# Weight ring deepened from three slots to four, raw and low-part weight buffers sharing storage, and modulation-row ring and FFN loop bounds re-cut to match

A Trainium2 kernel in raw Bass, reviewed for correctness before it was run.

## The reference

~~~python
import jax, jax.numpy as jnp
from jax import lax
import numpy as np
D_MODEL = 1024
BATCH = 1
SEQ = 128
DEPTH = 2
DEC_BATCH = 1
DEC_SEQ = 256
PAST_LEN = 128
GRID_W = 64
N_HEADS = 8
N_KV_HEADS = 2
HEAD_DIM = 64
GQA_GROUP = N_HEADS // N_KV_HEADS
AXIS_ROPE_DIM = HEAD_DIM // 2
ROPE_THETA = 10000.0
Q_BLOCK = 128
ATT_Q = N_HEADS * HEAD_DIM
ATT_KV = N_KV_HEADS * HEAD_DIM
CONV_CH = 512
CONV_K = 31
FOURIER_GROUPS = 4
FOURIER_GROUP_CH = 128
FOURIER_CH = FOURIER_GROUPS * FOURIER_GROUP_CH
SGU_GROUPS = 4
SGU_GROUP_CH = 128
SGU_CH = SGU_GROUPS * SGU_GROUP_CH
CHUNK = 128
FFN_DIM = 2816
N_SUBLAYERS = 3
N_MOD = 3 * N_SUBLAYERS
EVEN_IN = ATT_Q + 2 * ATT_KV + 2 * CONV_CH
EVEN_OUT = ATT_Q + CONV_CH
ODD_IN = FOURIER_CH + 2 * SGU_CH
ODD_OUT = FOURIER_CH + SGU_CH
N_EVEN = (DEPTH + 1) // 2
N_ODD = DEPTH // 2
RMS_EPS = 1e-6
LN_EPS = 1e-5
kernel_name = 'hybrid_diffusion_prefix_trunk_step'
def rms_norm(x, g):
    xf = x.astype(jnp.float32)
    y = xf * lax.rsqrt(jnp.mean(xf * xf, axis=-1, keepdims=True) + RMS_EPS)
    return (y * g.astype(jnp.float32)).astype(x.dtype)
def layer_norm(x, g, b):
    xf = x.astype(jnp.float32)
    mu = jnp.mean(xf, axis=-1, keepdims=True)
    xc = xf - mu
    var = jnp.mean(xc * xc, axis=-1, keepdims=True)
    return (xc * lax.rsqrt(var + LN_EPS) * g.astype(jnp.float32) + b.astype(jnp.float32)).astype(x.dtype)
def adaln(cond, w, b):
    return (jax.nn.silu(cond) @ w + b).reshape(cond.shape[0], N_MOD, D_MODEL)
def modulate(x, g, shift, scale):
    return rms_norm(x, g) * (1 + scale) + shift
def swiglu(h, w_in, w_out):
    gate, up = jnp.split(h @ w_in, 2, axis=-1)
    return (jax.nn.silu(gate) * up) @ w_out
def rope_tables(rows):
    t = jnp.arange(rows * GRID_W)
    row = (t // GRID_W).astype(jnp.float32)
    col = (t % GRID_W).astype(jnp.float32)
    inv_freq = 1.0 / (ROPE_THETA ** (jnp.arange(0, AXIS_ROPE_DIM, 2, dtype=jnp.float32) / AXIS_ROPE_DIM))
    ang = jnp.concatenate([row[:, None] * inv_freq, col[:, None] * inv_freq], axis=-1)
    return jnp.cos(ang), jnp.sin(ang)
def apply_rope(x, cos, sin):
    xf = x.astype(jnp.float32).reshape(*x.shape[:-1], HEAD_DIM // 2, 2)
    x0, x1 = xf[..., 0], xf[..., 1]
    cs = cos[None, :, None, :]
    sn = sin[None, :, None, :]
    out = jnp.stack([x0 * cs - x1 * sn, x0 * sn + x1 * cs], axis=-1)
    return out.reshape(x.shape).astype(x.dtype)
def block_attention(q, k, v):
    bsz, lq = q.shape[0], q.shape[1]
    nb = lq // Q_BLOCK
    qb = q.reshape(bsz, nb, Q_BLOCK, N_KV_HEADS, GQA_GROUP, HEAD_DIM).swapaxes(0, 1)
    scale = HEAD_DIM ** -0.5
    def one_block(qblk):
        s = jnp.einsum('bqkgd,bskd->bkgqs', qblk, k).astype(jnp.float32) * scale
        p = jax.nn.softmax(s, axis=-1).astype(v.dtype)
        return jnp.einsum('bkgqs,bskd->bqkgd', p, v)
    out = lax.map(one_block, qb)
    return out.swapaxes(0, 1).reshape(bsz, lq, ATT_Q)
def depthwise_conv(x, w, b):
    y = lax.conv_general_dilated(
        x, w[:, None, :], window_strides=(1,), padding=[(CONV_K // 2, CONV_K // 2)],
        dimension_numbers=('NWC', 'WIO', 'NWC'), feature_group_count=x.shape[-1])
    return y + b
def even_mixer(h, w_in, w_out, q_g, k_g, conv_w, conv_b, cn_g, cn_b, rope, ctx_kv):
    bsz, length, _ = h.shape
    q, k, v, a = jnp.split(h @ w_in, [ATT_Q, ATT_Q + ATT_KV, ATT_Q + 2 * ATT_KV], axis=-1)
    q = rms_norm(q.reshape(bsz, length, N_HEADS, HEAD_DIM), q_g)
    k = rms_norm(k.reshape(bsz, length, N_KV_HEADS, HEAD_DIM), k_g)
    v = v.reshape(bsz, length, N_KV_HEADS, HEAD_DIM)
    if ctx_kv is None:
        own_kv = (k, v)
        attn = block_attention(q, k, v)
    else:
        cos, sin = rope
        ck, cv = ctx_kv
        attn = block_attention(apply_rope(q, cos, sin),
                               jnp.concatenate([ck, apply_rope(k, cos, sin)], axis=1),
                               jnp.concatenate([cv, v], axis=1))
        own_kv = None
    glu = a[..., :CONV_CH] * jax.nn.sigmoid(a[..., CONV_CH:])
    conv = jax.nn.silu(layer_norm(depthwise_conv(glu, conv_w, conv_b), cn_g, cn_b))
    return jnp.concatenate([attn, conv], axis=-1) @ w_out, own_kv
def odd_mixer(h, w_in, w_out, sn_g, sn_b, w_s, b_s):
    bsz, length, _ = h.shape
    f, u, v = jnp.split(h @ w_in, [FOURIER_CH, FOURIER_CH + SGU_CH], axis=-1)
    f = f.reshape(bsz, length, FOURIER_GROUPS, FOURIER_GROUP_CH).astype(jnp.float32)
    four = jnp.fft.fft2(f, axes=(1, 3), norm='ortho').real.astype(h.dtype).reshape(bsz, length, FOURIER_CH)
    v = layer_norm(v, sn_g, sn_b).reshape(bsz, length // CHUNK, CHUNK, SGU_GROUPS, SGU_GROUP_CH)
    v = jnp.einsum('gpq,bnqgc->bnpgc', w_s, v) + jnp.swapaxes(b_s, 0, 1)[:, :, None]
    sgu = u * v.reshape(bsz, length, SGU_CH)
    return jnp.concatenate([four, sgu], axis=-1) @ w_out, None
def macaron_layer(x, mod, norm_g, ffn_in, ffn_out, mixer):
    m = mod[:, :, None, :]
    x = x + 0.5 * m[:, 2] * swiglu(modulate(x, norm_g[0], m[:, 0], m[:, 1]), ffn_in[0], ffn_out[0])
    mixed, own_kv = mixer(modulate(x, norm_g[1], m[:, 3], m[:, 4]))
    x = x + m[:, 5] * mixed
    x = x + 0.5 * m[:, 8] * swiglu(modulate(x, norm_g[2], m[:, 6], m[:, 7]), ffn_in[1], ffn_out[1])
    return x, own_kv
def run_stream(x, cond, rope, ctx_k, ctx_v, w_mod, b_mod, norm_g, ffn_w_in, ffn_w_out,
               ev_w_in, ev_w_out, q_norm_g, k_norm_g, conv_w, conv_b, conv_norm_g, conv_norm_b,
               od_w_in, od_w_out, sgu_norm_g, sgu_norm_b, sgu_w, sgu_b):
    ks, vs = [], []
    for layer in range(DEPTH):
        mod = adaln(cond, w_mod[layer], b_mod[layer])
        j = layer // 2
        if layer % 2 == 0:
            ctx_kv = None if ctx_k is None else (ctx_k[:, j], ctx_v[:, j])
            def mixer(h):
                return even_mixer(h, ev_w_in[j], ev_w_out[j], q_norm_g[j], k_norm_g[j], conv_w[j],
                                  conv_b[j], conv_norm_g[j], conv_norm_b[j], rope, ctx_kv)
        else:
            def mixer(h):
                return odd_mixer(h, od_w_in[j], od_w_out[j], sgu_norm_g[j], sgu_norm_b[j],
                                 sgu_w[j], sgu_b[j])
        x, own_kv = macaron_layer(x, mod, norm_g[layer], ffn_w_in[layer], ffn_w_out[layer], mixer)
        if own_kv is not None:
            ks.append(own_kv[0])
            vs.append(own_kv[1])
    return x, ks, vs
def setup_inputs(seed: int = 0) -> dict:
    key = jax.random.key(seed)
    ks = jax.random.split(key, 25)
    def nrm(k, shape, s):
        return jax.random.normal(k, shape, jnp.float32) * s
    return {
        'x_prompt': nrm(ks[0], (BATCH, SEQ, D_MODEL), 1.0),
        'x_sample': nrm(ks[1], (DEC_BATCH, DEC_SEQ, D_MODEL), 1.0),
        'cache_k': nrm(ks[2], (DEC_BATCH, N_EVEN, PAST_LEN, N_KV_HEADS, HEAD_DIM), 1.0),
        'cache_v': nrm(ks[3], (DEC_BATCH, N_EVEN, PAST_LEN, N_KV_HEADS, HEAD_DIM), 1.0),
        'c': nrm(ks[4], (DEC_BATCH, D_MODEL), 1.0),
        'c_ctx': nrm(ks[5], (D_MODEL,), 1.0),
        'w_mod': nrm(ks[6], (DEPTH, D_MODEL, N_MOD * D_MODEL), 0.3 * D_MODEL ** -0.5),
        'b_mod': nrm(ks[7], (DEPTH, N_MOD * D_MODEL), 0.01),
        'norm_g': 1.0 + nrm(ks[8], (DEPTH, N_SUBLAYERS, D_MODEL), 0.05),
        'ffn_w_in': nrm(ks[9], (DEPTH, 2, D_MODEL, 2 * FFN_DIM), D_MODEL ** -0.5),
        'ffn_w_out': nrm(ks[10], (DEPTH, 2, FFN_DIM, D_MODEL), FFN_DIM ** -0.5),
        'ev_w_in': nrm(ks[11], (N_EVEN, D_MODEL, EVEN_IN), D_MODEL ** -0.5),
        'ev_w_out': nrm(ks[12], (N_EVEN, EVEN_OUT, D_MODEL), EVEN_OUT ** -0.5),
        'q_norm_g': 1.0 + nrm(ks[13], (N_EVEN, HEAD_DIM), 0.05),
        'k_norm_g': 1.0 + nrm(ks[14], (N_EVEN, HEAD_DIM), 0.05),
        'conv_w': nrm(ks[15], (N_EVEN, CONV_K, CONV_CH), CONV_K ** -0.5),
        'conv_b': nrm(ks[16], (N_EVEN, CONV_CH), 0.01),
        'conv_norm_g': 1.0 + nrm(ks[17], (N_EVEN, CONV_CH), 0.05),
        'conv_norm_b': nrm(ks[18], (N_EVEN, CONV_CH), 0.01),
        'od_w_in': nrm(ks[19], (N_ODD, D_MODEL, ODD_IN), D_MODEL ** -0.5),
        'od_w_out': nrm(ks[20], (N_ODD, ODD_OUT, D_MODEL), ODD_OUT ** -0.5),
        'sgu_norm_g': 1.0 + nrm(ks[21], (N_ODD, SGU_CH), 0.05),
        'sgu_norm_b': nrm(ks[22], (N_ODD, SGU_CH), 0.01),
        'sgu_w': nrm(ks[23], (N_ODD, SGU_GROUPS, CHUNK, CHUNK), CHUNK ** -0.5),
        'sgu_b': 1.0 + nrm(ks[24], (N_ODD, SGU_GROUPS, CHUNK), 0.01),
    }
def reference(x_prompt, x_sample, cache_k, cache_v, c, c_ctx, w_mod, b_mod, norm_g, ffn_w_in,
              ffn_w_out, ev_w_in, ev_w_out, q_norm_g, k_norm_g, conv_w, conv_b, conv_norm_g,
              conv_norm_b, od_w_in, od_w_out, sgu_norm_g, sgu_norm_b, sgu_w, sgu_b):
    weights = (w_mod, b_mod, norm_g, ffn_w_in, ffn_w_out, ev_w_in, ev_w_out, q_norm_g, k_norm_g,
               conv_w, conv_b, conv_norm_g, conv_norm_b, od_w_in, od_w_out, sgu_norm_g,
               sgu_norm_b, sgu_w, sgu_b)
    y_prompt, ctx_ks, ctx_vs = run_stream(x_prompt, c_ctx[None, :], None, None, None, *weights)
    new_cache_k = jnp.stack(ctx_ks, axis=1)
    new_cache_v = jnp.stack(ctx_vs, axis=1)
    rows = x_sample.shape[1] // GRID_W
    rope = rope_tables(rows)
    y_sample, _, _ = run_stream(x_sample, c, rope, cache_k, cache_v, *weights)
    return (y_prompt, y_sample, new_cache_k, new_cache_v)
_drawn_inputs = setup_inputs
def setup_inputs(seed=0):
    import zlib
    import numpy as np
    out = dict(_drawn_inputs(seed))
    spreads = {}
    factors = {'cache_k': 8.0,
     'cache_v': 8.0,
     'b_mod': 3.836,
     'q_norm_g': 8.0,
     'conv_b': 8.0,
     'conv_norm_g': 8.0,
     'conv_norm_b': 8.0,
     'sgu_norm_g': 8.0,
     'sgu_norm_b': 8.0,
     'sgu_b': 8.0}
    for name, (base, spread) in spreads.items():
        noise = np.random.default_rng([zlib.crc32(name.encode()), seed]).standard_normal(out[name].shape)
        drawn = base * np.exp(spread * noise) if base else spread * noise
        out[name] = __import__('jax').numpy.asarray(drawn.astype(out[name].dtype))
    for name, factor in factors.items():
        out[name] = (out[name] * factor).astype(out[name].dtype)
    return out
~~~

## The kernel before

This version passed the check below.

Parts that the change does not touch are left out, as marked.

~~~python
from contextlib import ExitStack
import numpy as np
import concourse.bass as bass
import concourse.mybir as mybir
FP32 = mybir.dt.float32
F32R = mybir.dt.float32r
ALU = mybir.AluOpType
ACT = mybir.ActivationFunctionType
AX = mybir.AxisListType
P = 128
D_MODEL, CTX, LAT, PAST = 1024, 128, 256, 128
TOK = CTX + LAT
TT = TOK // P
SEGS = [(0, 0, CTX), (1, CTX, TOK)]
KT = D_MODEL // P
FFN = 2816
FT = FFN // P
HEADS, KV_HEADS, HD = 8, 2, 64
QT = HEADS * HD // P
GRID_W, THETA = 64, 10000.0
CONV_CH, CONV_K = 512, 31
CT = CONV_CH // P
PADW = CONV_K // 2
PAD_AT = [PADW, 2 * PADW + CTX]
PAD_N = 3 * PADW + TOK
CONV_N = PAD_N - (CONV_K - 1)
CONV_AT = [0, CTX + PADW]
N_MOD = 9
N_SUB = 6
MODT = N_MOD * KT
RMS_EPS, LN_EPS = 1e-6, 1e-5
EARLY_TAPS = 3
POOL_TILES, TAP_BUFS = [0, 3], 2
DVE_TILES = [1, 2]
RING = 3
MRING = 3
UNIT = 2048
HALF = UNIT // 2
FFN_OUT_UNITS = FT // 2
FFN_UNITS = FT + FFN_OUT_UNITS
M0_UNITS, M1_UNITS = 11, 10
_sizes = [FFN_UNITS, M0_UNITS, FFN_UNITS, FFN_UNITS, M1_UNITS, FFN_UNITS]
UNIT0 = [sum(_sizes[:i]) for i in range(6)]
UNITS = sum(_sizes)
PAIR = 2 * P
PAIR_TILES = 2
GROUPS_FIRST = 3
LOOPS = (FT - 1) // RING
FIRST_TILES = MRING * GROUPS_FIRST * PAIR_TILES
MOD_TILES = 2 * MODT - FIRST_TILES
TILES_BEFORE = {0: 3, 2: 0, 3: 0, 5: 2}
TILE_LOOPS = {0: LOOPS, 2: LOOPS, 3: LOOPS, 5: 2}
TILES_OUT = {0: [3, 3] + [2] * 8, 2: [2] + [1] * 9, 3: [3] + [2] * 8 + [0], 5: [0] * 10}
TILE0, _t = {}, 0
for _s in (0, 2, 3, 5):
    TILE0[_s] = _t
    _t += TILES_BEFORE[_s] + MRING * TILE_LOOPS[_s] + sum(TILES_OUT[_s])
assert _t == MOD_TILES and MRING == RING
LAYER_PAIRS = MODT // PAIR_TILES
FFN_OF = {0: (0, 0), 2: (0, 1), 3: (1, 0), 5: (1, 1)}
COND_ROWS = 32
COND_AT = 2 * (MRING - 1)
A_BMOD, A_NORM_G, A_ROWS = 0, MODT, MODT + N_SUB * KT
B_BMOD, B_CONV_B = 0, MODT
B_CN_G, B_CN_B, B_SN_G, B_SN_B = (B_CONV_B + CT * i for i in range(1, 5))
B_QG = B_CONV_B + 5 * CT
B_KG, B_ROWS = B_QG + 1, B_QG + 2
R_SWAP, R_COS, R_SIN, R_N = 0, P, P + LAT, P + 2 * LAT
F_CH, F_LAT, F_CTX, F_N = 0, 2 * P, 2 * P + 4 * LAT, 2 * P + 4 * LAT + 2 * P
def shape_constants():
# ... lines 71 to 78 left out
    sin = np.repeat(np.sin(ang), 2, axis=1).T * np.tile([-1.0, 1.0], half)[:, None]
    rope = np.concatenate([swap, np.tile(cos, (2, 1)), np.tile(sin, (2, 1))], axis=1)
# ... lines 81 to 88 left out
def weight_units(ffn_w_in, ffn_w_out, ev_w_in, ev_w_out, od_w_in, od_w_out):
# ... lines 90 to 112 left out
    for j, (kt0, d0) in enumerate(((0, 4), (0, 0), (4, 0), (4, 4))):
        out_block(UNIT0[4] + 6 + j, od_w_out[0], kt0, d0)
    return units.reshape(UNITS, P, UNIT)
def modulation_pairs(w_mod):
    n = MRING * GROUPS_FIRST
    w = w_mod[0, :, 0:n * PAIR].reshape(KT, P, n, PAIR).transpose(2, 1, 0, 3)
    return np.ascontiguousarray(w, dtype=np.float32).reshape(n, P, UNIT)
def modulation_rows(w_mod):
    w = w_mod.transpose(0, 2, 1).reshape(2 * MODT, P, D_MODEL)[FIRST_TILES:]
    return np.ascontiguousarray(w, dtype=np.float32)
def build(nc, x_prompt, x_sample, cache_k, cache_v, c, c_ctx, b_mod, norm_g,
          q_norm_g, k_norm_g, conv_w, conv_b, conv_norm_g, conv_norm_b,
          sgu_norm_g, sgu_norm_b, sgu_w, sgu_b, k_ident, k_rope, k_fourier, w_units, w_pairs, w_rows,
          y_prompt, y_sample, new_cache_k, new_cache_v):
    ctx = ExitStack()
    with ctx:
        def sb(name, shape, dt=FP32, stack=ctx):
            return stack.enter_context(nc.sbuf_tensor(name, shape, dt))
        def sem(name):
            return ctx.enter_context(nc.semaphore(name))
        w_raw = sb("w_raw", [P, RING, UNIT])
        w_hi = sb("w_hi", [P, RING, UNIT], F32R)
        w_lo = sb("w_lo", [P, RING, UNIT], F32R)
        m_raw = sb("m_raw", [P, MRING, UNIT])
        x = sb("x", [P, KT, TOK])
        a_hi = sb("a_hi", [P, KT, TOK], F32R)
        a_lo = sb("a_lo", [P, KT, TOK], F32R)
        ident = sb("ident", [P, P])
        ones = sb("ones", [P, P])
        ones_mean = sb("ones_mean", [P, P])
        vec_a = sb("vec_a", [P, A_ROWS])
        vec_b = sb("vec_b", [P, B_ROWS])
        conv_wt = sb("conv_wt", [P, CT, CONV_K])
        cond = sb("cond", [P, KT, COND_AT + COND_ROWS])
        mod_pick = sb("mod_pick", [P, 2 * MRING])
        mod_part = sb("mod_part", [P, PAIR])
        mod_cols = sb("mod_cols", [P, 2 * MODT, 2])
        m_shift = sb("m_shift", [P, N_SUB, KT, 2])
        m_scale = sb("m_scale", [P, N_SUB, KT, 2])
# ... lines 152 to 202 left out
        fourier = sb("fourier", [P, F_N], stack=r)
        ws_nat = sb("ws_nat", [P, CT, P], stack=r)
        ws_t = sb("ws_t", [P, CT, P], stack=r)
        bs = sb("bs", [P, CT, P], stack=r)
        r.close()
        ps = ctx.enter_context(nc.psum_tensor("ps", [P, 8, 512], FP32))
        raw_in = [sem(f"raw_in{i}") for i in range(RING)]
        hi_done = sem("hi_done")
        lo_done = sem("lo_done")
        unit_done = sem("unit_done")
        mod_in = [sem(f"mod_in{i}") for i in range(MRING)]
        mod_used = sem("mod_used")
        tile_in = [sem(f"tile_in{i}") for i in range(MRING)]
        half_used, tile_used = sem("half_used"), sem("tile_used")
        rows_in, silu_rows = sem("rows_in"), sem("silu_rows")
        part_copied = sem("part_copied")
        cols_done = sem("cols_done")
        cols_copied = sem("cols_copied")
        const_in, cond_in, x_in = sem("const_in"), sem("cond_in"), sem("x_in")
        cond_t = sem("cond_t")
        vectors_in = sem("vectors_in")
        setup = sem("setup")
        pick_ready = sem("pick_ready")
        rows_t, rows_c = sem("rows_t"), sem("rows_c")
        cond_ready = sem("cond_ready")
# ... lines 228 to 254 left out
        ln_added = sem("ln_added")
        o_in, o_copied, o_t, o_tc, o_z_done, o_z_copied, o_sgu, o_bias, o_four = (
            sem(n) for n in ("o_in", "o_copied", "o_t", "o_tc", "o_z_done", "o_z_copied", "o_sgu", "o_bias",
                             "o_four"))
        block = ctx.enter_context(nc.Block())
        def slot(u):
            return u % RING
        def probs(m):
            return e_sig if m % 2 else prob
        def conv_sum():
            return rot[:].rearrange("p a b -> p (a b)")[:, 0:CONV_N]
        def mod_rows(b):
            return m_raw[:, b, 0:D_MODEL]
        def cond_row(cnd):
            return m_raw[:, cnd, D_MODEL:UNIT]
        def row_products():
            return m_raw[:, 2, D_MODEL:UNIT]
        @block.sync
        def _(sp):
            def load_unit(u, i=0):
                sp.wait_ge(lo_done, u + 1 + RING * i)
                sp.dma_start(w_raw[:, slot(u), :].unsqueeze(1),
                             w_units[bass.ds(u + i * RING, 1)].rearrange("u p n -> p u n")).then_inc(raw_in[slot(u)], 16)
            def load_pair(group, b, i=0):
                sp.wait_ge(mod_used, MRING * group + b + 1 + MRING * i)
                sp.dma_start(m_raw[:, b, :].unsqueeze(1),
                             w_pairs[bass.ds(MRING * group + b + i * MRING, 1)].rearrange("u p n -> p u n")
                             ).then_inc(mod_in[b], 16)
            def load_tile(n, i=0):
                if n >= MRING:
                    sp.wait_ge(tile_used, n - MRING + 1 + MRING * i)
                sp.dma_start(mod_rows(n % MRING).unsqueeze(1),
                             w_rows[bass.ds(n + MRING * i, 1)].rearrange("t p n -> p t n")).then_inc(tile_in[n % MRING], 16)
            def load_ffn(s):
                u0, n = UNIT0[s], TILE0[s]
                if s == 0:
                    for pair in range(MRING, MRING * GROUPS_FIRST):
                        if pair == MRING * GROUPS_FIRST - 2:
                            load_unit(u0)
                        load_pair(pair // MRING, pair % MRING)
                else:
                    load_unit(u0)
                load_unit(u0 + 1)
                load_unit(u0 + 2)
                if s == 0:
                    sp.wait_ge(mod_used, MRING * (GROUPS_FIRST + 1))
                    for cnd, src in enumerate((c_ctx.unsqueeze(0), c)):
                        sp.dma_start(cond_row(cnd), src.to_broadcast([P, D_MODEL])).then_inc(rows_in, 16)
                for _ in range(TILES_BEFORE[s]):
                    load_tile(n)
                    n += 1
                done = 0
                for rounds, with_tiles in ((TILE_LOOPS[s], True), (LOOPS - TILE_LOOPS[s], False)):
                    if rounds:
                        with sp.Fori(0, rounds) as i:
                            for b in range(RING):
                                load_unit(u0 + 3 + RING * done + b, i)
                                if with_tiles:
                                    load_tile(n + b, i)
                        done += rounds
                n += MRING * TILE_LOOPS[s]
                for j, tiles in enumerate(TILES_OUT[s]):
                    if j < FFN_OUT_UNITS - 2:
                        load_unit(u0 + FT + 2 + j)
                    for _ in range(tiles):
                        load_tile(n)
                        n += 1
            sp.dma_start(ident[:], k_ident).then_inc(const_in, 16)
            sp.dma_start(cond_rows[0:KT, :], c_ctx.rearrange("(r n) -> r n", n=P)).then_inc(cond_in, 16)
            sp.dma_start(cond_rows[KT:2 * KT, :], c[0].rearrange("(r n) -> r n", n=P)).then_inc(cond_in, 16)
            for b in range(MRING):
                load_pair(0, b)
            sp.dma_start(x_nat[:, 0, :], x_prompt[0]).then_inc(x_in, 16)
            sp.dma_start(x_nat[:, 1:TT, :], x_sample[0].rearrange("(a p) n -> p a n", p=P)).then_inc(x_in, 16)
            load_ffn(0)
            u = UNIT0[1]
            for n in range(5):
                load_unit(u + n)
            sp.wait_ge(a_ready, 2 * KT)
            sp.wait_ge(unit_done, RING + UNIT0[1])
            for dst, src in ((rope[:], k_rope), (ck_nat[:], cache_k[0, 0].rearrange("t g d -> t (g d)")),
                             (v_nat[:, TT, :], cache_v[0, 0].rearrange("t g d -> t (g d)"))):
                sp.dma_start(dst, src).then_inc(e_in, 16)
            for n in range(5, M0_UNITS):
                load_unit(u + n)
# ... lines 340 to 342 left out
            for j in range(M1_UNITS):
                load_unit(u + j)
                if j == 3:
                    sp.wait_ge(a_ready, 5 * KT)
                    sp.wait_ge(unit_done, RING + u)
                    for dst, src in ((fourier[:], k_fourier), (ws_nat[:], sgu_w[0].rearrange("g p q -> p g q"))):
                        sp.dma_start(dst, src).then_inc(o_in, 16)
                    for g in range(CT):
                        sp.dma_start(bs[:, g, :], sgu_b[0, g:g + 1, :].to_broadcast([P, P])).then_inc(o_in, 16)
            load_ffn(5)
            for tt in range(TT):
                sp.wait_ge(out_c, tt + 1)
                dst = y_prompt[0] if tt == 0 else y_sample[0, (tt - 1) * P:tt * P, :]
                sp.dma_start(dst, x_nat[:, tt, :]).then_inc(out_done, 16)
            sp.wait_ge(out_done, 16 * TT)
            sp.wait_ge(cache_out, 32)
        @block.gpsimd
        def _(pool):
# ... lines 361 to 363 left out
            def add_squares(n):
                for d in range(1, ADDED):
# ... lines 366 to 368 left out
                    first = n_sq[:, 0, :] if d == 1 else n_acc[:]
                    nc.gpsimd.tensor_tensor(n_acc[:], first, n_sq[:, d, :], ALU.add).then_inc(acc_done, 1)
            add_squares(0)
            add_squares(1)
            pool.wait_ge(unit_done, RING + UNIT0[1])
            pool.wait_ge(a_ready, 2 * KT)
            nc.gpsimd.memset(padded[:], 0.0).then_inc(e_zero, 1)
# ... lines 376 to 411 left out
        def _(act):
# ... lines 413 to 431 left out
            def split(u, i=0):
                act.wait_ge(raw_in[slot(u)], 16 * (u // RING + 1) + 16 * i)
                act.wait_ge(unit_done, u + 1 + RING * i)
                nc.scalar.activation(w_hi[:, slot(u), :], w_raw[:, slot(u), :], ACT.Copy).then_inc(hi_done, 1)
            def preload(n, func):
                nc.scalar.activation(warm[:, n:n + 1], ones[:, 0:1], func)
# ... lines 438 to 444 left out
            def norm(n):
                for d in range(KT):
                    for cnd, lo, hi in SEGS:
                        act.wait_ge(full_done, 2 * (KT * n + d) + cnd + 1)
                        nc.scalar.activation(a_hi[:, d, lo:hi], n_full[:, d, lo:hi], ACT.Identity,
                                             bias=m_shift[:, n, d, cnd:cnd + 1]).then_inc(a_hi_done, 1)
            def ffn(s):
                u0, f = UNIT0[s], FFN_AT[s]
                def step(t, b, i):
                    split(u0 + t + 2, i)
                    act.wait_ge(unit_done, RING + u0 + t + 1 + RING * i)
                    act.wait_ge(h_ready, FT * f + t + 1 + RING * i)
                    nc.scalar.activation(glu[:, 0, :], ps[:, 2 * b, 0:TOK], ACT.Silu).then_inc(silu_done, 1)
                    act.wait_ge(prod_done, RING + FT * f + t + 1 + RING * i)
                    nc.scalar.activation(h_hi[:, bass.ds(t + RING * i, 1), :], glu[:],
                                         ACT.Copy).then_inc(h_hi_done, 1)
                step(0, 0, 0)
                with act.Fori(0, LOOPS) as i:
                    for b in range(RING):
                        step(1 + b, (1 + b) % RING, i)
                split(u0 + FT + 2)
                ahead = min(FFN_UNITS - FT - 2, UNITS - (u0 + FT + 3))
                with act.Fori(0, ahead // RING) as i:
                    for b in range(RING):
                        split(u0 + FT + 3 + b, i)
                for b in range(ahead // RING * RING, ahead):
                    split(u0 + FT + 3 + b)
                if s < 5:
                    split(u0 + FFN_UNITS + 1)
            norm_stats(0)
            for v in range(2):
                act.wait_ge(rows_t, v + 1)
# ... lines 477 to 484 left out
            for cnd in range(2):
                nc.scalar.activation(cond_row(cnd), cond_row(cnd), ACT.Silu).then_inc(silu_rows, 1)
            ffn(0)
            norm_stats(1)
            norm(1)
            u = UNIT0[1]
            def sigmoid(n, j):
                act.wait_ge(unit_done, RING + u + n + 1)
                if j >= 2:
                    act.wait_ge(glu_done, j - 1)
# ... lines 495 to 514 left out
            for n in range(2, 5):
                split(u + n + 2)
                tap_products(0, 6 * n - 8, 6 * n - 2)
                act.wait_ge(unit_done, RING + u + n + 1)
                for h in range(2):
                    m = 2 * (n - 2) + h
# ... lines 521 to 611 left out
            for j in range(6):
                split(u + j + 2)
                act.wait_ge(unit_done, RING + u + j + 1)
                for h in range(2):
                    n = 2 * j + h
# ... lines 617 to 658 left out
        def _(dve):
            self_n = [0]
            def mark(ins):
                ins.then_inc(dve_self, 1)
                self_n[0] += 1
                return self_n[0]
            def split(u, i=0):
                dve.wait_ge(hi_done, u + 1 + RING * i)
                nc.vector.tensor_tensor(w_lo[:, slot(u), :], w_raw[:, slot(u), :], w_hi[:, slot(u), :].bitcast(FP32),
                                        ALU.subtract).then_inc(lo_done, 1)
            def part_copy(g, i=0):
                dve.wait_ge(mod_used, MRING * (g + 2) + MRING * i)
                if g:
                    dve.wait_ge(cols_done, g + i)
                nc.vector.tensor_copy(mod_part[:], ps[:, 6, 0:PAIR]).then_inc(part_copied, 1)
            def cols_copy(g, i=0):
                dve.wait_ge(cols_done, g + 1 + i)
                n = MRING * PAIR_TILES
                dst = mod_cols[:, bass.ds(n * g + n * i, n), :].rearrange("p (a q) c -> p q a c", a=MRING)
                nc.vector.tensor_copy(dst, ps[:, 7, 0:2 * n].rearrange("p (q a c) -> p q a c", q=PAIR_TILES, a=MRING)
                                      ).then_inc(cols_copied, 1)
            def mod_tile(n, i=0):
                dve.wait_ge(tile_in[n % MRING], 16 * (n // MRING + 1) + 16 * i)
                if n:
                    dve.wait_ge(half_used, n + MRING * i)
                for cnd, out, done in ((0, row_products(), half_used), (1, mod_rows(n % MRING), tile_used)):
                    nc.vector.scalar_tensor_tensor(
                        out, mod_rows(n % MRING), 1.0, cond_row(cnd), ALU.mult, ALU.mult,
                        accum_out=mod_cols[:, bass.ds(FIRST_TILES + n + MRING * i, 1), cnd]).then_inc(done, 1)
            def mod_ready(tiles):
                dve.wait_ge(cols_copied, 1 + GROUPS_FIRST)
                if tiles > FIRST_TILES:
                    dve.wait_ge(tile_used, tiles - FIRST_TILES)
            def bias(s, which):
                layer, m = s // 3, 3 * (s % 3) + which
                v, base = (vec_a, A_BMOD) if layer == 0 else (vec_b, B_BMOD)
                return v[:, base + m * KT:base + (m + 1) * KT].unsqueeze(2).to_broadcast([P, KT, 2])
            def raw_mod(s, which):
                t = (s // 3) * MODT + (3 * (s % 3) + which) * KT
                return mod_cols[:, t:t + KT, :]
            def modulation_in(s):
                dve.wait_ge(rows_c, 2)
                mod_ready((3 * s + 2) * KT)
                mark(nc.vector.tensor_tensor(m_shift[:, s], raw_mod(s, 0), bias(s, 0), ALU.add))
                dve.wait_ge(dve_self, mark(nc.vector.tensor_tensor(m_scale[:, s], raw_mod(s, 1), bias(s, 1), ALU.add)))
                g = vec_a[:, A_NORM_G + s * KT:A_NORM_G + (s + 1) * KT].unsqueeze(2).to_broadcast([P, KT, 2])
                dve.wait_ge(dve_self, mark(nc.vector.scalar_tensor_tensor(
                    m_scale[:, s], m_scale[:, s], 1.0, g, ALU.add, ALU.mult)))
            def modulation_gate(s):
# ... lines 708 to 710 left out
                if s % 3 != 1:
                    dve.wait_ge(dve_self, mark(nc.vector.tensor_scalar(m_gate[:, s], m_gate[:, s], 0.5, None, ALU.mult)))
            def residual(s, d):
                for cnd, lo, hi in SEGS:
                    ins = nc.vector.scalar_tensor_tensor(x[:, d, lo:hi], ps[:, d, lo:hi], m_gate[:, s, d, cnd:cnd + 1],
                                                         x[:, d, lo:hi], ALU.mult, ALU.add)
                ins.then_inc(x_ready, 1)
            def norm_stats(n, unit=None):
                if unit is not None:
                    split(unit)
                dve.wait_ge(stat_done, n + 1)
                nc.vector.tensor_scalar(stat[:, 0:TT], ps[:, 0, 0:TT], 1.0 / D_MODEL, RMS_EPS,
                                        ALU.mult, ALU.add).then_inc(ms_done, 1)
                dve.wait_ge(root_done, n + 1)
                dve.wait_ge(dve_self, mark(nc.vector.reciprocal(stat[:, 8:8 + TT], stat[:, 4:4 + TT])))
                nc.vector.tensor_tensor(n_diag[:], ident[:].unsqueeze(1).to_broadcast([P, TT, P]),
                                        stat[:, 8:8 + TT].unsqueeze(2).to_broadcast([P, TT, P]), ALU.mult).then_inc(diag_done, 1)
            def norm(n):
                bank = BC_BANK[n]
                dve.wait_ge(bc_done, n + 1)
                for d in range(KT + 1):
                    if d < KT:
                        for cnd, lo, hi in SEGS:
                            nc.vector.scalar_tensor_tensor(n_full[:, d, lo:hi], ps[:, bank, lo:hi],
                                                           m_scale[:, n, d, cnd:cnd + 1], x[:, d, lo:hi],
                                                           ALU.mult, ALU.mult).then_inc(full_done, 1)
                    if d >= 1:
                        e = d - 1
                        for cnd, lo, hi in SEGS:
                            dve.wait_ge(a_hi_done, 2 * (KT * n + e) + cnd + 1)
                            ins = nc.vector.scalar_tensor_tensor(a_lo[:, e, lo:hi], n_full[:, e, lo:hi],
                                                                 m_shift[:, n, e, cnd:cnd + 1],
                                                                 a_hi[:, e, lo:hi].bitcast(FP32), ALU.add, ALU.subtract)
                        ins.then_inc(a_ready, 1)
            def ffn(s):
                u0, f, n = UNIT0[s], FFN_AT[s], TILE0[s]
                def step(t, b, i, tile):
                    split(u0 + t + 2, i)
                    dve.wait_ge(silu_done, FT * f + t + 1 + RING * i)
                    nc.vector.tensor_tensor(glu[:, 0, :], glu[:, 0, :], ps[:, 2 * b + 1, 0:TOK],
                                            ALU.mult).then_inc(prod_done, 1)
                    dve.wait_ge(h_hi_done, FT * f + t + 1 + RING * i)
                    nc.vector.tensor_tensor(h_lo[:, bass.ds(t + RING * i, 1), :], glu[:],
                                            h_hi[:, bass.ds(t + RING * i, 1), :].bitcast(FP32),
                                            ALU.subtract).then_inc(h_ready, 1)
                    if tile is not None:
                        mod_tile(tile, i)
                if s == 0:
                    dve.wait_ge(silu_rows, 2)
                for _ in range(TILES_BEFORE[s]):
                    mod_tile(n)
                    n += 1
                step(0, 0, 0, None)
                done = 0
                for rounds, with_tiles in ((TILE_LOOPS[s], True), (LOOPS - TILE_LOOPS[s], False)):
                    if rounds:
                        with dve.Fori(0, rounds) as i:
                            for b in range(RING):
                                step(1 + RING * done + b, (1 + b) % RING, i, n + b if with_tiles else None)
                        done += rounds
                n += MRING * TILE_LOOPS[s]
                for j, tiles in enumerate(TILES_OUT[s]):
                    if u0 + FT + 2 + j < UNITS:
                        split(u0 + FT + 2 + j)
                    for _ in range(tiles):
                        mod_tile(n)
                        n += 1
                modulation_gate(s)
                for d in range(KT):
                    if d < KT - 1:
                        dve.wait_ge(y_done, (KT - 1) * f + M_Y[s] + d + 1)
                    else:
                        dve.wait_ge(unit_done, RING + u0 + FFN_UNITS)
                    residual(s, d)
                if s < 5:
                    modulation_in(s + 1)
            dve.sem_inc(lo_done, RING)
            dve.sem_inc(part_copied, 1)
            dve.sem_inc(cols_copied, 1)
# ... lines 790 to 845 left out
            NS = 2 * TT * (QT + 1)
            dve.wait_ge(qk_stat, 1)
            nc.vector.tensor_scalar(stat[:, 0:NS], ps[:, 6, 0:NS], 1.0 / HD, RMS_EPS, ALU.mult, ALU.add).then_inc(qk_ms, 1)
            dve.wait_ge(qk_root, 1)
            dve.wait_ge(dve_self, mark(nc.vector.reciprocal(stat_row[:, 0:NS], stat_row[:, 0:NS])))
            nc.vector.tensor_copy(qk_wide[:], stat_row[:, 0:NS].unsqueeze(2).to_broadcast([P, NS, HD])).then_inc(qk_wide_done, 1)
            split(u + 7)
            taps(1, 28, CONV_K)
            glu_mul(2)
            for j in range(QT + 1):
                dve.wait_ge(qk_bc, j + 1)
                col = B_QG if j < QT else B_KG
                nc.vector.scalar_tensor_tensor(qk[:, j, :], qk[:, j, :], vec_b[:, col:col + 1], ps[:, BC_BANKS[j], 0:TOK],
                                               ALU.mult, ALU.mult).then_inc(qk_normed, 1)
            dve.wait_ge(e_in, 48)
            dve.wait_ge(qk_normed, QT + 1)
# ... lines 862 to 875 left out
            def attention(m):
# ... lines 877 to 881 left out
                dve.wait_ge(dve_self, a)
                nc.vector.tensor_scalar(smaxn[:, at], smax[:, at], -(HD ** -0.5), None, ALU.mult).then_inc(max_done, 1)
            def normalize(m):
                width = CTX if m % TT == 0 else LAT + PAST
# ... lines 886 to 923 left out
            def layer_norm_scale(m, bank, diag):
                dve.wait_ge(ln_stat, m + 1)
                nc.vector.tensor_scalar(stat[:, 0:TT], ps[:, bank, 0:TT], 1.0 / CONV_CH, LN_EPS, ALU.mult, ALU.add).then_inc(ln_ms, 1)
                dve.wait_ge(ln_root, m + 1)
                dve.wait_ge(dve_self, mark(nc.vector.reciprocal(stat[:, 8:8 + TT], stat_row[:, 0:TT])))
# ... lines 929 to 938 left out
            for j in range(CT):
                nc.vector.tensor_tensor(qk_sq[:, j, :].rearrange("p (a b) -> p a b", a=TT),
                                        qk[:, j, :].rearrange("p (a b) -> p a b", a=TT),
                                        ps[:, 4:4 + TT, TOK:], ALU.mult).then_inc(ln_y, 1)
            for j in range(CT):
                mix_low(QT + j, qk[:, j, :])
            split(u + 11)
            for d in range(KT):
                if d % 4 < 3:
                    dve.wait_ge(y_done, (KT - 1) + (d // 4) * 3 + d % 4 + 1)
                else:
                    dve.wait_ge(unit_done, RING + u + 10 + d // 4)
                residual(1, d)
            modulation_in(2)
# ... lines 953 to 970 left out
            for j in range(CT):
                nc.vector.tensor_tensor(o_sq[:, j, :], o_v[:, j, :], ps[:, 4, 0:TOK], ALU.mult).then_inc(ln_y, 1)
            split(u + 8)
            for g in range(CT):
# ... lines 975 to 981 left out
            for g in range(CT):
# ... lines 983 to 987 left out
                dve.wait_ge(o_copied, 12)
                nc.vector.tensor_tensor(o_sq[:, g, :], o_sq[:, g, :], o_u[:, g, :], ALU.mult).then_inc(o_bias, 1)
            for g in range(CT):
                dve.wait_ge(mix_hi, 2 * QT + 2 * CT + g + 1)
# ... lines 992 to 996 left out
            for d in range(KT):
                if d % 4 < 3:
                    dve.wait_ge(y_done, 3 * (KT - 1) + 6 + (d // 4) * 3 + d % 4 + 1)
                else:
                    dve.wait_ge(unit_done, RING + u + 9 + d // 4)
                residual(4, d)
            modulation_in(5)
# ... lines 1004 to 1007 left out
        def _(pe):
# ... lines 1009 to 1015 left out
            def in_unit(u, banks, i=0):
                pe.wait_ge(lo_done, RING + u + 1 + RING * i)
                for k in range(KT):
                    for h in range(2):
                        ins = three(ps[:, banks + h, 0:TOK], tile_of(w_hi, u, h * KT + k), tile_of(w_lo, u, h * KT + k),
                                    a_hi[:, k, :], a_lo[:, k, :], k == 0, k == KT - 1)
                ins.then_inc(unit_done, 1)
            def first_units(u, banks, n, together=True):
                if not together:
                    for k in range(KT):
                        pe.wait_ge(a_ready, KT * n + k + 1)
                        if k == 0:
                            pe.wait_ge(lo_done, RING + u + 1)
                        for h in range(2):
                            ins = three(ps[:, banks[0] + h, 0:TOK], tile_of(w_hi, u, h * KT + k),
                                        tile_of(w_lo, u, h * KT + k), a_hi[:, k, :], a_lo[:, k, :], k == 0, k == KT - 1)
                    ins.then_inc(unit_done, 1)
                    in_unit(u + 1, banks[1])
                    return
                for m in range(2):
                    pe.wait_ge(lo_done, RING + u + m + 1)
                for k in range(KT):
                    pe.wait_ge(a_ready, KT * n + k + 1)
                    for m in range(2):
# ... lines 1040 to 1042 left out
                        if k == KT - 1:
                            ins.then_inc(unit_done, 1)
            def mod_sums(g, b, i=0):
                pe.wait_ge(mod_in[b], 16 * (g + 1) + 16 * i)
# ... lines 1047 to 1073 left out
            def norm_spread(n):
                pe.wait_ge(diag_done, n + 1)
                spread(BC_BANK[n], n_diag).then_inc(bc_done, 1)
            def norm(n):
                norm_sums(n)
                norm_spread(n)
            def ffn(s):
                u0, f = UNIT0[s], FFN_AT[s]
                def step(t, i):
                    pe.wait_ge(prod_done, FT * f + t + 1 + RING * i)
                    in_unit(u0 + t, 2 * (t % RING), i)
                first_units(u0, (0, 2), s, s != 0)
                with pe.Fori(0, LOOPS - 1) as i:
                    for b in range(RING):
                        step(2 + b, i)
                for t in range(2 + RING * (LOOPS - 1), FT):
                    step(t, 0)
                def out_unit(u, t, i, first=False):
                    pe.wait_ge(lo_done, RING + u + 1 + RING * i)
                    for h in range(2):
                        fm = bass.ds(2 * t + h + 2 * RING * i, 1)
                        mhi, mlo = h_hi[:, fm, :], h_lo[:, fm, :]
                        for d in (2, 3, 4, 5, 6, 7, 0, 1) if first else range(KT):
                            if first and h == 0 and d in (2, 4, 0):
                                pe.wait_ge(prod_done, RING + FT * f + FT - {2: 2, 4: 1, 0: 0}[d])
                            ins = three(ps[:, d:d + 1, 0:TOK], tile_of(w_hi, u, h * KT + d), tile_of(w_lo, u, h * KT + d),
                                        mhi, mlo, first and h == 0, False)
                    ins.then_inc(unit_done, 1)
                pe.wait_ge(h_ready, 1 + FT * f + 2)
                out_unit(u0 + FT, 0, 0, True)
                pe.wait_ge(h_ready, 1 + FT * (f + 1))
                with pe.Fori(0, (FFN_OUT_UNITS - 2) // RING) as i:
                    for b in range(RING):
                        out_unit(u0 + FT + 1 + b, 1 + b, i)
                u = u0 + FFN_UNITS - 1
                pe.wait_ge(lo_done, RING + u + 1)
                for d in range(KT):
                    for h in range(2):
                        ft = FT - 2 + h
                        ins = three(ps[:, d, 0:TOK], tile_of(w_hi, u, h * KT + d), tile_of(w_lo, u, h * KT + d),
                                    h_hi[:, ft, :], h_lo[:, ft, :], False, h == 1)
                    ins.then_inc(y_done if d < KT - 1 else unit_done, 1)
            def proj_out(u, kt0, d0, last, ready, beside=None):
                pe.wait_ge(lo_done, RING + u + 1)
                for d in range(4):
                    for k in range(4):
                        if d == 0:
                            pe.wait_ge(mix_ready, ready + k + 1)
                        at = k * 4 + d
                        ins = three(ps[:, d0 + d, 0:TOK], tile_of(w_hi, u, at), tile_of(w_lo, u, at),
                                    a_hi[:, kt0 + k, :], a_lo[:, kt0 + k, :], not last and k == 0, last and k == 3)
                    if last:
                        ins.then_inc(y_done if d < 3 else unit_done, 1)
                    if d == 2 and beside is not None:
                        beside()
                if not last:
                    ins.then_inc(unit_done, 1)
            pe.sem_inc(unit_done, RING)
            pe.sem_inc(mod_used, MRING)
# ... lines 1133 to 1347 left out
FFN_AT = {0: 0, 2: 1, 3: 2, 5: 3}
M_Y = {0: 0, 2: 6, 3: 6, 5: 12}
O_BANK = [0, 2, 6, 0, 2, 6]
O_ZBANK = [0, 1, 2, 3, 5, 0]
O_VBANK = [7, 1, 2]
GLU_BANK = [0, 6, 4, 6]
QKV_BANK = {2: 2, 3: 4, 4: 0}
BC_BANKS = [0, 1, 2, 3, 7]
SWAP_BANKS = [(0, 2, 2), (2, 4, 0), (4, 5, 1)]
ADDED = KT - 2
SCORE_BANK = [4, 2]
PAIR_STEPS = QT * TT
BC_BANK = [5, 5, 7, 7, 7, 7]
_INS = ["x_prompt", "x_sample", "cache_k", "cache_v", "c", "c_ctx", "b_mod", "norm_g", "q_norm_g", "k_norm_g",
        "conv_w", "conv_b", "conv_norm_g", "conv_norm_b", "sgu_norm_g", "sgu_norm_b", "sgu_w", "sgu_b"]
_PROJECTIONS = ["ffn_w_in", "ffn_w_out", "ev_w_in", "ev_w_out", "od_w_in", "od_w_out"]
_OUTS = [(1, CTX, D_MODEL), (1, LAT, D_MODEL), (1, 1, CTX, KV_HEADS, HD), (1, 1, CTX, KV_HEADS, HD)]
def kernel(**inputs):
# ... lines 1366 to 1374 left out
    for name, a in named.items():
        arrays[f"in_{name}"] = a
        args.append(nc.dram_tensor(f"in_{name}", a.shape, mybir.dt.from_np(a.dtype), kind="ExternalInput").ap())
    for i, shape in enumerate(_OUTS):
        args.append(nc.dram_tensor(f"out_{i}", shape, FP32, kind="ExternalOutput").ap())
# ... lines 1380 to 1383 left out
~~~

## The change

The weight stream gets four slots instead of three. The raw weights and their low parts share one SBUF region, so the vector engine subtracts in place and the deeper ring takes less space than before. FFN input units now rotate through all eight PSUM banks. Modulation row tiles get their own four-slot ring inside `m_raw`, with the two condition rows in its third part and products in a new `m_prod`. The loops, tile schedule, load order and first output unit's bank order are recut for a period of four.

~~~diff
--- before.py
+++ after.py
@@ -31,10 +31,11 @@
 RMS_EPS, LN_EPS = 1e-6, 1e-5
 EARLY_TAPS = 3
 POOL_TILES, TAP_BUFS = [0, 3], 2
 DVE_TILES = [1, 2]
-RING = 3
+RING = 4
 MRING = 3
+TRING = 4
 UNIT = 2048
 HALF = UNIT // 2
 FFN_OUT_UNITS = FT // 2
 FFN_UNITS = FT + FFN_OUT_UNITS
@@ -44,19 +45,19 @@
 UNITS = sum(_sizes)
 PAIR = 2 * P
 PAIR_TILES = 2
 GROUPS_FIRST = 3
-LOOPS = (FT - 1) // RING
+LOOPS = (FT - 2) // RING
 FIRST_TILES = MRING * GROUPS_FIRST * PAIR_TILES
 MOD_TILES = 2 * MODT - FIRST_TILES
-TILES_BEFORE = {0: 3, 2: 0, 3: 0, 5: 2}
+TILES_BEFORE = {0: TRING, 2: 0, 3: 0, 5: 0}
 TILE_LOOPS = {0: LOOPS, 2: LOOPS, 3: LOOPS, 5: 2}
-TILES_OUT = {0: [3, 3] + [2] * 8, 2: [2] + [1] * 9, 3: [3] + [2] * 8 + [0], 5: [0] * 10}
+TILES_OUT = {0: [3] * 2 + [2] * 8, 2: [2, 2] + [1] * 8, 3: [2] * 10, 5: [0] * 10}
 TILE0, _t = {}, 0
 for _s in (0, 2, 3, 5):
     TILE0[_s] = _t
-    _t += TILES_BEFORE[_s] + MRING * TILE_LOOPS[_s] + sum(TILES_OUT[_s])
-assert _t == MOD_TILES and MRING == RING
+    _t += TILES_BEFORE[_s] + TRING * TILE_LOOPS[_s] + sum(TILES_OUT[_s])
+assert _t == MOD_TILES and TRING == RING
 LAYER_PAIRS = MODT // PAIR_TILES
 FFN_OF = {0: (0, 0), 2: (0, 1), 3: (1, 0), 5: (1, 1)}
 COND_ROWS = 32
 COND_AT = 2 * (MRING - 1)
@@ -129,12 +130,15 @@
         def sb(name, shape, dt=FP32, stack=ctx):
             return stack.enter_context(nc.sbuf_tensor(name, shape, dt))
         def sem(name):
             return ctx.enter_context(nc.semaphore(name))
-        w_raw = sb("w_raw", [P, RING, UNIT])
+        r = ExitStack()
+        w_raw = sb("w_raw", [P, RING, UNIT], stack=r)
+        r.close()
+        w_lo = sb("w_lo", [P, RING, UNIT], F32R)
         w_hi = sb("w_hi", [P, RING, UNIT], F32R)
-        w_lo = sb("w_lo", [P, RING, UNIT], F32R)
         m_raw = sb("m_raw", [P, MRING, UNIT])
+        m_prod = sb("m_prod", [P, D_MODEL])
         x = sb("x", [P, KT, TOK])
         a_hi = sb("a_hi", [P, KT, TOK], F32R)
         a_lo = sb("a_lo", [P, KT, TOK], F32R)
         ident = sb("ident", [P, P])
@@ -211,9 +215,9 @@
         lo_done = sem("lo_done")
         unit_done = sem("unit_done")
         mod_in = [sem(f"mod_in{i}") for i in range(MRING)]
         mod_used = sem("mod_used")
-        tile_in = [sem(f"tile_in{i}") for i in range(MRING)]
+        tile_in = [sem(f"tile_in{i}") for i in range(TRING)]
         half_used, tile_used = sem("half_used"), sem("tile_used")
         rows_in, silu_rows = sem("rows_in"), sem("silu_rows")
         part_copied = sem("part_copied")
         cols_done = sem("cols_done")
@@ -263,29 +267,27 @@
             return e_sig if m % 2 else prob
         def conv_sum():
             return rot[:].rearrange("p a b -> p (a b)")[:, 0:CONV_N]
         def mod_rows(b):
-            return m_raw[:, b, 0:D_MODEL]
+            return m_raw[:, b // 2, b % 2 * D_MODEL:(b % 2 + 1) * D_MODEL]
         def cond_row(cnd):
-            return m_raw[:, cnd, D_MODEL:UNIT]
-        def row_products():
-            return m_raw[:, 2, D_MODEL:UNIT]
+            return mod_rows(TRING + cnd)
         @block.sync
         def _(sp):
             def load_unit(u, i=0):
-                sp.wait_ge(lo_done, u + 1 + RING * i)
+                sp.wait_ge(unit_done, u + 1 + RING * i)
                 sp.dma_start(w_raw[:, slot(u), :].unsqueeze(1),
                              w_units[bass.ds(u + i * RING, 1)].rearrange("u p n -> p u n")).then_inc(raw_in[slot(u)], 16)
             def load_pair(group, b, i=0):
                 sp.wait_ge(mod_used, MRING * group + b + 1 + MRING * i)
                 sp.dma_start(m_raw[:, b, :].unsqueeze(1),
                              w_pairs[bass.ds(MRING * group + b + i * MRING, 1)].rearrange("u p n -> p u n")
                              ).then_inc(mod_in[b], 16)
             def load_tile(n, i=0):
-                if n >= MRING:
-                    sp.wait_ge(tile_used, n - MRING + 1 + MRING * i)
-                sp.dma_start(mod_rows(n % MRING).unsqueeze(1),
-                             w_rows[bass.ds(n + MRING * i, 1)].rearrange("t p n -> p t n")).then_inc(tile_in[n % MRING], 16)
+                if n >= TRING:
+                    sp.wait_ge(tile_used, n - TRING + 1 + TRING * i)
+                sp.dma_start(mod_rows(n % TRING).unsqueeze(1),
+                             w_rows[bass.ds(n + TRING * i, 1)].rearrange("t p n -> p t n")).then_inc(tile_in[n % TRING], 16)
             def load_ffn(s):
                 u0, n = UNIT0[s], TILE0[s]
                 if s == 0:
                     for pair in range(MRING, MRING * GROUPS_FIRST):
@@ -311,12 +313,11 @@
                                 load_unit(u0 + 3 + RING * done + b, i)
                                 if with_tiles:
                                     load_tile(n + b, i)
                         done += rounds
-                n += MRING * TILE_LOOPS[s]
+                n += TRING * TILE_LOOPS[s]
                 for j, tiles in enumerate(TILES_OUT[s]):
-                    if j < FFN_OUT_UNITS - 2:
-                        load_unit(u0 + FT + 2 + j)
+                    load_unit(u0 + FT + 1 + j)
                     for _ in range(tiles):
                         load_tile(n)
                         n += 1
             sp.dma_start(ident[:], k_ident).then_inc(const_in, 16)
@@ -458,11 +459,12 @@
                     act.wait_ge(prod_done, RING + FT * f + t + 1 + RING * i)
                     nc.scalar.activation(h_hi[:, bass.ds(t + RING * i, 1), :], glu[:],
                                          ACT.Copy).then_inc(h_hi_done, 1)
                 step(0, 0, 0)
+                step(1, 1, 0)
                 with act.Fori(0, LOOPS) as i:
                     for b in range(RING):
-                        step(1 + b, (1 + b) % RING, i)
+                        step(2 + b, (2 + b) % RING, i)
                 split(u0 + FT + 2)
                 ahead = min(FFN_UNITS - FT - 2, UNITS - (u0 + FT + 3))
                 with act.Fori(0, ahead // RING) as i:
                     for b in range(RING):
@@ -677,15 +679,15 @@
                 dst = mod_cols[:, bass.ds(n * g + n * i, n), :].rearrange("p (a q) c -> p q a c", a=MRING)
                 nc.vector.tensor_copy(dst, ps[:, 7, 0:2 * n].rearrange("p (q a c) -> p q a c", q=PAIR_TILES, a=MRING)
                                       ).then_inc(cols_copied, 1)
             def mod_tile(n, i=0):
-                dve.wait_ge(tile_in[n % MRING], 16 * (n // MRING + 1) + 16 * i)
+                dve.wait_ge(tile_in[n % TRING], 16 * (n // TRING + 1) + 16 * i)
                 if n:
-                    dve.wait_ge(half_used, n + MRING * i)
-                for cnd, out, done in ((0, row_products(), half_used), (1, mod_rows(n % MRING), tile_used)):
+                    dve.wait_ge(half_used, n + TRING * i)
+                for cnd, out, done in ((0, m_prod[:], half_used), (1, mod_rows(n % TRING), tile_used)):
                     nc.vector.scalar_tensor_tensor(
-                        out, mod_rows(n % MRING), 1.0, cond_row(cnd), ALU.mult, ALU.mult,
-                        accum_out=mod_cols[:, bass.ds(FIRST_TILES + n + MRING * i, 1), cnd]).then_inc(done, 1)
+                        out, mod_rows(n % TRING), 1.0, cond_row(cnd), ALU.mult, ALU.mult,
+                        accum_out=mod_cols[:, bass.ds(FIRST_TILES + n + TRING * i, 1), cnd]).then_inc(done, 1)
             def mod_ready(tiles):
                 dve.wait_ge(cols_copied, 1 + GROUPS_FIRST)
                 if tiles > FIRST_TILES:
                     dve.wait_ge(tile_used, tiles - FIRST_TILES)
@@ -760,16 +762,17 @@
                 for _ in range(TILES_BEFORE[s]):
                     mod_tile(n)
                     n += 1
                 step(0, 0, 0, None)
+                step(1, 1, 0, None)
                 done = 0
                 for rounds, with_tiles in ((TILE_LOOPS[s], True), (LOOPS - TILE_LOOPS[s], False)):
                     if rounds:
                         with dve.Fori(0, rounds) as i:
                             for b in range(RING):
-                                step(1 + RING * done + b, (1 + b) % RING, i, n + b if with_tiles else None)
+                                step(2 + RING * done + b, (2 + b) % RING, i, n + b if with_tiles else None)
                         done += rounds
-                n += MRING * TILE_LOOPS[s]
+                n += TRING * TILE_LOOPS[s]
                 for j, tiles in enumerate(TILES_OUT[s]):
                     if u0 + FT + 2 + j < UNITS:
                         split(u0 + FT + 2 + j)
                     for _ in range(tiles):
@@ -1082,30 +1085,31 @@
                 def step(t, i):
                     pe.wait_ge(prod_done, FT * f + t + 1 + RING * i)
                     in_unit(u0 + t, 2 * (t % RING), i)
                 first_units(u0, (0, 2), s, s != 0)
-                with pe.Fori(0, LOOPS - 1) as i:
+                with pe.Fori(0, LOOPS) as i:
                     for b in range(RING):
                         step(2 + b, i)
-                for t in range(2 + RING * (LOOPS - 1), FT):
-                    step(t, 0)
                 def out_unit(u, t, i, first=False):
                     pe.wait_ge(lo_done, RING + u + 1 + RING * i)
                     for h in range(2):
                         fm = bass.ds(2 * t + h + 2 * RING * i, 1)
                         mhi, mlo = h_hi[:, fm, :], h_lo[:, fm, :]
-                        for d in (2, 3, 4, 5, 6, 7, 0, 1) if first else range(KT):
-                            if first and h == 0 and d in (2, 4, 0):
-                                pe.wait_ge(prod_done, RING + FT * f + FT - {2: 2, 4: 1, 0: 0}[d])
+                        for d in (4, 5, 6, 7, 0, 1, 2, 3) if first else range(KT):
+                            if first and h == 0 and d % 2 == 0:
+                                pe.wait_ge(prod_done, RING + FT * f + FT - {4: 3, 6: 2, 0: 1, 2: 0}[d])
                             ins = three(ps[:, d:d + 1, 0:TOK], tile_of(w_hi, u, h * KT + d), tile_of(w_lo, u, h * KT + d),
                                         mhi, mlo, first and h == 0, False)
                     ins.then_inc(unit_done, 1)
                 pe.wait_ge(h_ready, 1 + FT * f + 2)
                 out_unit(u0 + FT, 0, 0, True)
                 pe.wait_ge(h_ready, 1 + FT * (f + 1))
-                with pe.Fori(0, (FFN_OUT_UNITS - 2) // RING) as i:
+                rounds = (FFN_OUT_UNITS - 2) // RING
+                with pe.Fori(0, rounds) as i:
                     for b in range(RING):
                         out_unit(u0 + FT + 1 + b, 1 + b, i)
+                for t in range(1 + RING * rounds, FFN_OUT_UNITS - 1):
+                    out_unit(u0 + FT + t, t, 0)
                 u = u0 + FFN_UNITS - 1
                 pe.wait_ge(lo_done, RING + u + 1)
                 for d in range(KT):
                     for h in range(2):
~~~

## The check

The check is the build for the chip, then a run in the instruction-level simulator with its race detector on. The run must end, and the outputs must be finite and agree with the reference within bounds. The ways it can end:

A. it passes
B. a data race: two accesses to the same memory (SBUF, PSUM or DRAM) that nothing orders, a PSUM bank conflict among them
C. a semaphore race: a wait that different increments can meet, or an increment or clear that is not ordered with a wait and can change what the wait sees
D. deadlock or hang: instructions wait on each other for ever, whether the build finds the cycle, the simulator stops, or the run times out
E. NaN or inf turns up in an output or on the way
F. wrong values: finite, but they differ from the reference by more than the check allows
G. a read of memory that was never written or still holds another tile's data, or an access out of bounds
H. the build refuses the kernel: no space, an operand or instruction that the hardware rules do not allow, or a check of the builder such as low-precision accumulation
I. the chip stops the program with an error

## The review, before the run

**Shared `w_raw`/`w_lo`.** The two tensors have equal size and are allocated one after the other around `r.close()`, the aliasing pattern already used for `fourier`.
- The order per slot is DMA, `raw_in`, ACT high part, `hi_done`, DVE in-place subtract, `lo_done`, PE, `unit_done`.
- The refill used to wait on `lo_done`, which would now let a DMA overwrite low parts PE still reads. It now uses `sp.wait_ge(unit_done, u + 1 + RING * i)`. With the initial `pe.sem_inc(unit_done, RING)`, that means unit u-4 is finished.
- That wait covers the PE read and, transitively, the ACT read and the DVE write. The subtract is elementwise on identical addresses.

**Space.** Weights go from 72 to 64 KiB per partition and `m_prod` adds 4 KiB, so the total falls.

**Loop counts.** FT=22 and LOOPS=5.
- ACT and DVE do steps 0, 1, then 2..21. PE does `first_units` for 0 and 1, then 2..21.
- SP loads u0..u0+2, 20 units in the loops (u0+3..u0+22), then u0+23..u0+32 from ten `TILES_OUT` entries.
- ACT splits u0+2..u0+24, then nine more as two rounds plus a remainder. For the last FFN it is exactly eight.
- PE output units are 0, 1..8 in the loop, 9 from the new remainder loop, and 10 last.

**Tiles.** 46+32+40+8 = 126 = `MOD_TILES`.
- Cumulative counts of 46, 78, 118 and 126 meet every `mod_ready`. Among the tightest are `modulation_in(2)` (64-18=46) and `modulation_in(5)` (136-18=118).
- Slots 0..3 occupy `m_raw[:, 0:2]` and the condition rows occupy `m_raw[:, 2]`, so they do not overlap. SP waits for `mod_used` 12 before replacing pair data.
- `half_used` orders writes to `m_prod`. `tile_used` orders slot refills.

**Deadlock on SP's single queue.**
- In the loop, load u0+4+k sits behind tile n+k, which needs tile n+k-4. DVE finished that tile four steps earlier.
- In the output phase, load u0+24+j sits behind group j's tiles. With at most three tiles per group and four slots, the needed `tile_used` was reached before DVE blocks on that split.
- Load u0+26 needs the first output unit. That unit needs only products and splits DVE has already issued.
- In mixer 0, `load_unit(u+4)` now waits for unit u, ahead of the `e_in` DMAs. The visible `e_in` consumer comes far later. Unit u also implies the split of u+1, so SP's old ordering knowledge is kept.

**PSUM.** This deserves the least trust, because banks 6 and 7 are newly written by step 3, and `prod_done`'s initial RING lets that step through without any product.
- In FFN 0 those banks held modulation sums. `modulation_in(0)` waits for every `cols_copied` before the norm whose `a_ready` PE requires.
- In FFNs 2, 3 and 5, bank 7 holds the norm broadcast. Its reads reach PE through `full_done`, `a_hi_done` and all eight `a_ready` increments, which `first_units` awaits.
- Step t waits for product t-4, so each bank pair is free.
- The last four steps, 18, 19, 20 and 21, use banks 4/5, 6/7, 0/1 and 2/3. The output waits {4:3, 6:2, 0:1, 2:0} match them exactly.

**Weakened implicit order.** ACT's split wait now proves one unit less. The visible FFN and mixer reads each have their own `unit_done` wait. Hidden mixer code could lean on the old slack, and a hidden initial `prod_done` credit not written as RING would break the ring. Both seem unlikely, given the symbolic waits throughout.

**Numerics.** Arithmetic and accumulation order within each output are unchanged. The first output unit only visits banks in another order, and each gets a fresh start flag.

Chances: A 86%, B 6%, C 1%, D 3%, E 0.5%, F 1.5%, G 0.5%, H 1%, I 0.5%.

Forecast: A

## The result

The version passed the check. It also gave the right result on a Trainium2 chip.

## An earlier try

An earlier version of this change failed with a data race:

~~~text
RaceCondition: Single-core race (core 0)
WRITE(m_raw) without proper synchronization with prior op WRITE(m_raw) which is DVE instruction #72, but this WRITE is only synchronized with DVE instructions through #65. The current op is SDMA packets on HWDGE queue of SP (qSPDynamicHW) engines 0,1,2,3,4,5,6,7,8,9,10,11,12,13,14,15 (#31 on engine 0).
Prior Instruction I-2621 : DVE TensorScalarPtr out=[dt.float32@m_raw_set+3072:[[6144, 128], [1, 1024]], dt.float32@mod_cols_set:R[DVE_tmp_2619][[288, 128], [2, 1]]] in=[dt.float32@m_raw_set+3072:[[6144, 128], [1, 1024]], 1, dt.float32@m_raw_set+5120:[[6144, 128], [1, 1024]]] op0=AluOpType.mult reverse0=False op1=AluOpType.mult reverse1=False apply_transpose=False is_tensor_scalar_addr=False is_scalar_tensor_tensor=True is_tensor_tensor_scan=False negate_second_output=False  update:S[tile_used]++1
[cut]
~~~

From that version to this one:

~~~diff
--- before.py
+++ after.py
@@ -43,21 +43,21 @@
 _sizes = [FFN_UNITS, M0_UNITS, FFN_UNITS, FFN_UNITS, M1_UNITS, FFN_UNITS]
 UNIT0 = [sum(_sizes[:i]) for i in range(6)]
 UNITS = sum(_sizes)
 PAIR = 2 * P
 PAIR_TILES = 2
 GROUPS_FIRST = 3
 LOOPS = (FT - 2) // RING
 FIRST_TILES = MRING * GROUPS_FIRST * PAIR_TILES
 MOD_TILES = 2 * MODT - FIRST_TILES
-TILES_BEFORE = {0: 3, 2: 0, 3: 0, 5: 0}
+TILES_BEFORE = {0: TRING, 2: 0, 3: 0, 5: 0}
 TILE_LOOPS = {0: LOOPS, 2: LOOPS, 3: LOOPS, 5: 2}
-TILES_OUT = {0: [3] * 3 + [2] * 7, 2: [2, 2] + [1] * 8, 3: [2] * 10, 5: [0] * 10}
+TILES_OUT = {0: [3] * 2 + [2] * 8, 2: [2, 2] + [1] * 8, 3: [2] * 10, 5: [0] * 10}
 TILE0, _t = {}, 0
 for _s in (0, 2, 3, 5):
     TILE0[_s] = _t
     _t += TILES_BEFORE[_s] + TRING * TILE_LOOPS[_s] + sum(TILES_OUT[_s])
 assert _t == MOD_TILES and TRING == RING
 LAYER_PAIRS = MODT // PAIR_TILES
 FFN_OF = {0: (0, 0), 2: (0, 1), 3: (1, 0), 5: (1, 1)}
 COND_ROWS = 32
 COND_AT = 2 * (MRING - 1)
~~~

## Which parts matter

Each of these was run through the same check:

- the change without its part at lines 267 to 287 (from `return m_raw[:, b, 0:D_MODEL]`) of the kernel before: was refused by the build ("IndexError: index 3 for dimension 1 is out of range [0, 3) for [128, 3, 2048]. Note bass does not support negative indexing. /   line 814, in _: ffn(0) /   line 765, in ffn: mod_tile(n)")

## Why

**The tile ring.** This is the place the runs decide. `load_tile` picks its wait in Python: `if n >= TRING:`. Inside `Fori` the traced `n` is fixed and the trip enters only as `TRING * i`, so an instruction traced without the wait has none on any trip.

The earlier try set `TILES_BEFORE` for FFN 0 to 3. The loop's first `load_tile` was then traced with n = 3, below 4. From trip 1 on it refilled slot 3 without the `tile_used` wait for that slot's previous tile.

The report matches that slot. Offset 3072 is `mod_rows(3)`, since 1 * 2048 + 1024 = 3072. Offset 5120 is `mod_rows(5)`, the second condition row. The prior writer updates `tile_used`, so it is the second, in-place product of `mod_tile`.

With `TILES_BEFORE = {0: TRING, ...}` the unguarded tiles are 0 to 3, each the first in its slot. The loop starts at n = 4, and every load traced from there on carries `sp.wait_ge(tile_used, n - TRING + 1 + TRING * i)`. One tile left `TILES_OUT` in exchange, and 4 + 20 + 22 = 46 still meets `modulation_in(2)`.

**Tile layout.** `m_raw` has three parts, so four slots need the half-part indexing `m_raw[:, b // 2, ...]`. The run without the part at lines 267 to 287 was refused with "index 3 for dimension 1 is out of range [0, 3)". That refusal comes first, so it tests nothing else in the part.

**Shared raw and low buffer.**
- The subtract reads and writes the same slot bytes, and PE then reads them as `w_lo`. The refill therefore has to wait for PE.
- `sp.wait_ge(unit_done, u + 1 + RING * i)` does this. With the initial increment of RING, it means unit u-4 is complete.
- Keeping the old `lo_done` wait would let a DMA overwrite low parts PE still needs (not run).

**PSUM rotation.**
- Step t writes banks 2*(t % 4) and the next one. It waits for `prod_done` of FT*f + t + 1, which with a credit of four means product t-4 is done.
- The last four steps, 18 to 21, use banks 4/5, 6/7, 0/1 and 2/3. `{4: 3, 6: 2, 0: 1, 2: 0}` waits for products 18, 19, 20 and 21 in that order. Keeping the old map and order would let an output start in a bank that the vector engine's product has not yet read (not run).
- In FFNs 2, 3 and 5 bank 7 also holds the norm broadcast. `first_units` waits for all eight `a_ready` increments, which follow the vector engine's reads of it.

**Loop counts.**
- Two peeled steps and five trips of four make 22.
- The output phase runs unit 0, then 1 to 8, then 9 from the new remainder loop, then 10. Without the remainder loop, unit 9 would be skipped and `unit_done` would fall one short (not run).

**Not settled.** No run isolates the `unit_done` refill wait, the bank order or the remainder loop. Their sufficiency rests on the pass together with the arithmetic above. The initial `prod_done` credit and part of the mixer code are not printed.

## On a chip

This version also gave the right result on a Trainium2 chip, so a correct run is shown, but nothing shown gives its speed or its behaviour over many runs. The in-place subtract reuses identical addresses. By the Trainium skill's page on VectorE perf modes, `tensor_tensor` has no two-port mode, so the hazard described there for overlapping operands in 2×_2P does not apply.

## The review in hindsight

The forecast was right. Its main sound steps were the re-reading of `load_unit`'s wait as "unit u-4 is finished" and the match of the last four steps' banks to the `prod_done` offsets. Together these address the two largest changes of storage, though no run isolates either.

There is one gap. "`tile_used` orders slot refills" is true of this version, but the review shows no check of which traced loads carry the wait. The condition `if n >= TRING:` drops it for small n, and a load traced inside `Fori` keeps that choice on all trips.

The earlier try failed exactly there, with three tiles preloaded into a ring of four. The check is short. FFN 0 starts at `TILE0` 0, `TILES_BEFORE` adds 4, so the loop's smallest n is 4 and the guard holds. The review summed 46 + 32 + 40 + 8, but the same sum came out with the faulty split, so the total could not have told the two apart.

The review gave PSUM the least trust. The runs shown put the proven fragility in the tile ring's preload instead.

## What to carry to other kernels

When a ring is deepened, look for Python conditions that omit a wait for the first fills, and find the smallest index traced inside a hardware loop. If the condition omits the wait at that index, the wait is missing on every trip, and a refill on a later trip races unless something else orders it. Matching totals do not show this: with a condition like the one here, check that the smallest index traced in the loop is at least the ring depth. When two stages come to share one buffer, recheck that the refill waits for the last reader.
